# A change to a kernel

A Trainium2 kernel in raw Bass. Each change is traced through the code before it is run; then its result is given, and at the end why.

## The inputs

From the reference program:

~~~python
D_MODEL = 1024
BATCH = 1
SEQ = 512
DEPTH = 2
N_MIXERS = 2
EPS = 1e-6
SSM_EXPAND = 2
SSM_D_INNER = SSM_EXPAND * D_MODEL
SSM_HEAD_DIM = 64
SSM_HEADS = SSM_D_INNER // SSM_HEAD_DIM
SSM_GROUPS = 8
SSM_HEADS_PER_GROUP = SSM_HEADS // SSM_GROUPS
SSM_STATE = 128
SSM_CONV = 4
SSM_CHUNK = 128
SSM_BC_DIM = SSM_GROUPS * SSM_STATE
SSM_CONV_DIM = SSM_D_INNER + 2 * SSM_BC_DIM
SSM_IN_DIM = SSM_D_INNER + SSM_CONV_DIM + SSM_HEADS
ATT_HEAD_DIM = 64
ATT_Q_HEADS = D_MODEL // ATT_HEAD_DIM
ATT_KV_HEADS = 4
ATT_GQA = ATT_Q_HEADS // ATT_KV_HEADS
ATT_WIDTH = ATT_Q_HEADS * ATT_HEAD_DIM
ATT_KV_WIDTH = ATT_KV_HEADS * ATT_HEAD_DIM
ATT_IN_DIM = 2 * ATT_WIDTH + 2 * ATT_KV_WIDTH
WINDOW = 128
ATT_BLOCK = 128
ROPE_THETA = 500000.0
ROPE_DIM = ATT_HEAD_DIM // 4
N_SSM_LAYERS = (DEPTH + 1) // 2
N_ATT_LAYERS = DEPTH // 2
DEPTH_2 = 1
GDN_HEADS = 4
GDN_HEAD_DIM = 128
MLSTM_HEADS = 4
MLSTM_HEAD_DIM = 128
GDN_W = GDN_HEADS * GDN_HEAD_DIM
CONV_WIDTH = 4
GDN_CHUNK = 64
def setup_inputs(seed=0):
    out = dict(first_inputs(seed))
    for name, value in second_inputs(seed + 1).items():
        if name != "x":
            out[name + "_2"] = value
    return out
def setup_inputs(seed=0):
    import zlib
    import numpy as np
    out = dict(_drawn_inputs(seed))
    spreads = {}
    factors = {'att_sinks': 7.412,
     'norm_mix_w_2': 8.0,
     'gdn_norm_w_2': 22.122,
     'mlstm_i_bias_2': 41.374,
     'mlstm_norm_w_2': 64.0,
     'norm_xa_w_2': 22.646,
     'norm_mem_w_2': 22.414,
     'norm_ffn_w_2': 64.0,
     'peer_u_2': 2.676,
     'norm_final_w_2': 32.342}
    for name, (base, spread) in spreads.items():
        noise = np.random.default_rng([zlib.crc32(name.encode()), seed]).standard_normal(out[name].shape)
        drawn = base * np.exp(spread * noise) if base else spread * noise
        out[name] = __import__('jax').numpy.asarray(drawn.astype(out[name].dtype))
    for name, factor in factors.items():
        out[name] = (out[name] * factor).astype(out[name].dtype)
    return out
~~~

## The kernel

This version passes the check below. Parts that the changes do not touch are left out, as marked.

~~~python
from contextlib import ExitStack
import concourse.bass as bass
from concourse import mybir
F32 = mybir.dt.float32
F32R = mybir.dt.float32r
U32 = mybir.dt.uint32
I32 = mybir.dt.int32
ALU = mybir.AluOpType
ACT = mybir.ActivationFunctionType
AX = mybir.AxisListType
P = 128
SEQ = 512
TT = SEQ // P
D = 1024
DT = D // P
# ... lines 16 to 19 left out
DI = 2048
# ... lines 21 to 24 left out
XS_T, BC_T = DI // P, GROUPS * STATE // P
CM_T = XS_T + 2 * BC_T
# ... lines 27 to 40 left out
        self.eng, self.sem, self.n, self.turn = eng, sem, start, None
# ... lines 42 to 51 left out
        self.turn, self.n = (i, per, self.n), 0
# ... lines 53 to 55 left out
        self.turn, self.n = None, base + count * per
class Machine:
# ... lines 58 to 63 left out
        self.banks = [ctx.enter_context(nc.psum_tensor(f"bank{i}", [P, 512], F32)) for i in range(8)]
# ... lines 65 to 81 left out
        self.after = sb("after", [P, P])
# ... lines 83 to 95 left out
    def open_parts(self, scope):
        self.parts = scope.enter_context(self.nc.sbuf_tensor(f"w_parts_{self.unit}", [P, 2, 2, UNIT], F32R))
    def at(self, kb, name, shape, dtype=F32):
        return self.nc.alloc_sbuf_tensor_at(name, shape, dtype, offset=self.floor + int(kb * 1024))
    def place_parts(self):
        self.parts = self.at(PARTS_AT, f"w_parts_{self.unit}", [P, 2, 2, UNIT], F32R)
# ... lines 102 to 105 left out
    def row(self, name, width):
        return self.row_at(self.ins["row_at"][name], width)
    def row_at(self, at, width):
        r = self.ins["rows"]
        return bass.AP(tensor=r.tensor, offset=r.offset + at, ap=[[0, P], [1, width]])
# ... lines 111 to 130 left out
def split_weights(m, pool, n):
    u0 = m.split
    m.split += n
    zeros = m.zero[:, :].broadcast_to([P, UNIT])
    def four(i, first, fresh):
        for s in range(RING):
            pool.wait_ge(m.w_loaded[s], i * 16 + 16 * (first // RING + 1))
            pool.sem_inc(m.w_held, 1)
            if s >= 2 or not fresh:
                pool.wait_ge(m.w_used, i * RING + (first + s - 1))
                pool.sem_inc(m.w_held, 1)
            high, low = (m.parts[:, s % 2, x, :] for x in range(2))
            pool.tensor_tensor(high, m.ring[:, s, :], zeros, ALU.add).then_inc(m.w_high, 1)
            pool.wait_ge(m.w_high, i * RING + (first + s + 1))
            pool.sem_inc(m.w_held, 1)
            pool.tensor_tensor(low, m.ring[:, s, :], high, ALU.subtract).then_inc(m.w_split, 1)
    if u0 == 0:
        four(0, 0, True)
        u0, n = RING, n - RING
    with pool.Fori(0, n // RING) as i:
        four(i, u0, False)
def split_ahead(m, pool, n, parts=None, pause=None):
    for u in range(m.split, m.split + n):
        high, low = ((m.parts if parts is None else parts)[:, u % 2, x, :] for x in range(2))
        pool.wait_ge(m.w_loaded[u % RING], 16 * (u // RING + 1))
        if parts is None:
            pool.wait_ge(m.w_used, u - 1)
        pool.tensor_tensor(high, m.ring[:, u % RING, :], m.zero[:, :].broadcast_to([P, UNIT]), ALU.add).then_inc(m.w_high, 1)
        pool.wait_ge(m.w_high, u + 1)
        if pause is not None and u == m.split:
            pool.wait_ge(*pause)
        pool.tensor_tensor(low, m.ring[:, u % RING, :], high, ALU.subtract).then_inc(m.w_split, 1)
    m.split += n
PASSES = ((0, 0), (0, 1), (1, 0))
def columns_out(m, pe, n, rhs, width, free, free0, banks):
    u0 = m.unit
    m.unit += n
    with pe.Fori(0, n // RING) as i:
        for s in range(RING):
            pe.wait_ge(m.w_split, i * RING + (u0 + s + 1))
            pe.wait_ge(free, i * RING + (free0 + s))
            mm = column(m, pe, s, rhs, banks[s][:, 0:width])
            mm.then_inc(m.w_used, 1)
def column(m, pe, s, rhs, out, ready=None):
    for k in range(DT):
        if ready is not None:
            pe.wait_ge(ready, k + 1)
# ... lines 178 to 181 left out
def nothing(c, at):
    pass
def tokens_out(m, pe, chunks, kt, lhs, tiles, done, before_bank, bank_of, ready=None, after=nothing):
    for c in range(chunks):
        for kk in range(kt // 2):
            u = m.unit
            m.unit += 1
            pe.wait_ge(m.w_split, u + 1)
            if ready is not None and c == 0:
                pe.wait_ge(ready, 2 * kk + 2)
            for t in range(tiles):
                if kk == 0:
                    before_bank(c, t)
                for k in (2 * kk, 2 * kk + 1):
                    for a, b in PASSES:
                        mm = pe.matmul(bank_of(c, t)[:, :], lhs[a][:, k, t * P:(t + 1) * P],
                                       m.parts[:, u % 2, b, (k % 2) * 512:(k % 2 + 1) * 512],
                                       start=(k == 0 and (a, b) == PASSES[0]),
                                       stop=(k == kt - 1 and (a, b) == PASSES[-1]), skip_group_check=True)
                if kk == kt // 2 - 1:
                    if t < tiles - 1:
                        mm.then_inc(done, 1)
            mm.then_inc(m.w_used, 1)
            after(c, kk)
def wait_tokens(m, eng, u0, kt, tiles, done, c, t):
    if t < tiles - 1:
        eng.wait_ge(done, (tiles - 1) * c + t + 1)
    else:
        eng.wait_ge(m.w_used, u0 + (c + 1) * kt // 2)
class NormTurn:
    def __init__(self, m, c, name, src, turned, gain, tiles, width, banks, kb, kb_diag):
        self.m, self.src, self.turned = m, src, turned
        self.gain, self.tiles, self.width, self.banks = gain, tiles, width, banks
        self.diag = m.at(kb_diag, name + "_diag", [P, tiles, P])
        self.stat = m.at(kb_diag + 2, name + "_stat", [P, 3, tiles])
        self.squares = m.at(kb, name + "_squares", [P, tiles, width])
# ... lines 218 to 224 left out
    def vector(self, dve, step):
# ... lines 226 to 231 left out
        step(dve.tensor_scalar(st[:, 1, :], st[:, 0, :], 1.0 / self.width, EPS, ALU.mult, ALU.add))
# ... lines 233 to 240 left out
    def tensor(self, pe, ks):
        pe.wait_ge(self.diag_ready, self.tiles)
        for k in ks:
            if k >= len(self.banks):
                pe.wait_ge(self.turned_ready, k - len(self.banks) + 1)
            for t in range(self.tiles):
                mm = pe.matmul(self.banks[k % len(self.banks)][:, t * P:(t + 1) * P], self.src[:, t, k * P:(k + 1) * P],
                               self.diag[:, t, :], start=True, stop=True)
            mm.then_inc(self.turned_in_bank, 1)
    def scalar_turned(self, act):
        for k in range(self.width // P):
# ... lines 252 to 254 left out
    def vector_turned(self, dve):
        for k in range(self.width // P):
# ... lines 257 to 259 left out
class RootMean:
    def __init__(self, m, c, name, kb, pieces):
# ... lines 262 to 264 left out
        self.squared, self.mean_ready, self.ready = (m.sem(c, name + x) for x in ("_squared", "_mean", "_ready"))
# ... lines 266 to 280 left out
    def scalar(self, act):
        act.wait_ge(self.mean_ready, 1)
        act.activation(self.stat[:, 0, :], self.stat[:, 2, :], ACT.Sqrt).then_inc(self.ready, 1)
        act.wait_ge(self.ready, 1)
class RowOf:
    def __init__(self, m, c, name, kb, rms, bank):
        self.m, self.rms, self.bank = m, rms, bank
        self.diag = m.at(kb, name + "_diag", [P, TT, P])
        self.row = m.at(kb + 2, name + "_row", [P, SEQ])
        self.diag_ready, self.done = m.sem(c, name + "_diag"), m.sem(c, name + "_done")
    def vector_diag(self, dve):
        dve.wait_ge(self.rms.ready, 1)
        for t in range(TT):
            dve.tensor_scalar(self.diag[:, t, :], self.m.ident[:, :], self.rms.of(t), None, ALU.mult).then_inc(self.diag_ready, 1)
    def tensor(self, pe):
        pe.wait_ge(self.diag_ready, TT)
        for t in range(TT):
            mm = pe.matmul(self.bank[:, t * P:(t + 1) * P], self.m.ones[:, :], self.diag[:, t, :], start=True, stop=True)
        mm.then_inc(self.done, 1)
    def vector(self, dve, step):
        dve.wait_ge(self.done, 1)
        step(dve.tensor_copy(self.row[:, :], self.bank[:, :]))
class Turn:
    def __init__(self, m, c, name, src, h, gain, bank):
        self.m, self.src, self.h, self.gain, self.bank = m, src, h, gain, bank
        self.in_bank, self.high_ready, self.ready = (m.sem(c, name + x) for x in ("_in_bank", "_high", "_ready"))
    def tensor(self, pe, k, t):
        mm = pe.transpose(self.bank(k)[:, t * P:(t + 1) * P], self.src[:, t, k * P:(k + 1) * P], self.m.ident[:, :])
        if t == TT - 1:
            mm.then_inc(self.in_bank, 1)
    def scalar(self, act, k):
        act.wait_ge(self.in_bank, k + 1)
        act.activation(self.h[0][:, k, :], self.bank(k)[:, :], ACT.Copy, scale=self.gain(k)).then_inc(self.high_ready, 1)
    def vector(self, dve, k):
        dve.wait_ge(self.high_ready, k + 1)
# ... lines 316 to 321 stand in the diff
        self.out_done, self.added = m.sem(c, name + "_out_done"), m.sem(c, name + "_added")
        self.u0 = m.unit
        self.turn = Turn(m, c, name + "_turn", m.resid, h, gain, self.turn_bank)
    def bank_of(self, ch, t):
        return self.m.banks[(UPPER, LOWER)[ch] + t]
    def wait(self, eng, ch, t):
        wait_tokens(self.m, eng, self.u0, self.kt, TT, self.out_done, ch, t)
class PlainOut(Out):
    def __init__(self, m, c, name, kt, lhs, lhs_ready, h, gain, rms, junk):
        super().__init__(m, c, name, kt, lhs, lhs_ready, h, gain)
        self.rms, self.junk = rms, junk
    def turn_bank(self, k):
        return self.m.banks[UPPER + k % 4]
    def tensor(self, pe, before_bank=nothing, beside=nothing):
        def after(ch, kk):
            beside(ch, kk)
            if ch == 1 and kk < 2:
                pe.wait_ge(self.added, TT)
                for k in (2 * kk, 2 * kk + 1):
                    for t in range(TT):
                        self.turn.tensor(pe, k, t)
        tokens_out(self.m, pe, 2, self.kt, self.lhs, TT, self.out_done, before_bank, self.bank_of, self.lhs_ready, after)
        for t in range(TT):
            pe.wait_ge(self.added, TT + t + 1)
            for k in range(4, DT):
                if t == 0:
                    pe.wait_ge(self.turn.ready, k - 3)
                self.turn.tensor(pe, k, t)
    def vector(self, dve, step):
        for ch in range(2):
            for t in range(TT):
                self.wait(dve, ch, t)
                here = self.m.resid[:, t, ch * 512:(ch + 1) * 512]
                dve.tensor_tensor(here, here, self.bank_of(ch, t)[:, :], ALU.add).then_inc(self.added, 1)
# ... lines 356 to 373 left out
class NormedOut(Out):
    def __init__(self, m, c, name, kt, lhs, lhs_ready, h, gain, rms, y, junk, kb, post, extra=None):
        super().__init__(m, c, name, kt, lhs, lhs_ready, h, gain)
        self.rms, self.y, self.junk, self.extra = rms, y, junk, extra
# ... lines 378 to 381 left out
        self.gain_loaded, self.squared, self.mean_ready, self.rstd_ready = (m.sem(c, name + x) for x in
                                                                            ("_gain_loaded", "_squared", "_mean", "_rstd"))
    def turn_bank(self, k):
# ... lines 385 to 392 stand in the diff
                self.turn.tensor(pe, k, t)
    def vector(self, dve, step):
        st, y = self.stat, self.y
        dve.wait_ge(self.gain_loaded, 16)
        for ch in range(2):
            for t in range(TT):
                here = slice(ch * 512, (ch + 1) * 512)
                dve.wait_ge(self.squared, TT * ch + t + 1)
                last = dve.tensor_tensor(y[:, t, here], self.bank_of(ch, t)[:, :], self.gain_row[:, here], ALU.mult)
# ... lines 402 to 415 left out
    def scalar(self, act):
        for ch in range(2):
            for t in range(TT):
                self.wait(act, ch, t)
                act.activation(self.junk[:, t, ch * 512:(ch + 1) * 512], self.bank_of(ch, t)[:, :], ACT.Square,
# ... lines 421 to 452 left out
def mamba(m, mem_h):
    nc = m.nc
    with ExitStack() as c:
# ... lines 456 to 459 left out
        with ExitStack() as c2:
            conved = c2.enter_context(nc.sbuf_tensor("ssm_conved", [P, CM_T, SEQ], F32))
# ... lines 462 to 467 left out
def convolve(m, dve, step, tiles, u1, taps, bias, row, acc, silu_done, conv_done):
    tap_at = m.ins["col_at"][taps]
    dve.sem_inc(conv_done, 4)
    with dve.Fori(0, tiles // 4) as i:
        step.loop(i, 16)
        for b in range(4):
# ... lines 474 to 476 left out
            step(dve.tensor_tensor(bank, bank, row, ALU.mult))
# ... lines 478 to 483 left out
            for late in (1, 2):
                step(dve.scalar_tensor_tensor(half[:, late:], bank[:, 0:SEQ - late], tap(3 - late),
                                              half[:, late:], ALU.mult, ALU.add))
            dve.scalar_tensor_tensor(half[:, 3:], bank[:, 0:SEQ - 3], tap(0), half[:, 3:],
                                     ALU.mult, ALU.add).then_inc(conv_done, 1)
        step.end_loop(tiles // 4)
def silu_convolved(act, tiles, conved, acc, silu_done, conv_done):
    act.sem_inc(silu_done, 2)
    with act.Fori(0, tiles // 2) as i:
        for b in range(2):
            act.wait_ge(conv_done, i * 2 + (4 + b + 1))
# ... lines 495 to 500 left out
class SmallOut:
    def __init__(self, m, c, name, width, banks, kb):
        self.m, self.width, self.banks = m, width, banks
        self.w = m.at(kb, name + "_w", [P, DT, width])
        self.parts = m.at(kb + 1, name + "_w_parts", [P, 2, DT, width], F32R)
        self.narrow = m.at(kb + 3, name + "_narrow", [P, SEQ])
        self.loaded, self.split, self.done, self.copied = (m.sem(c, f"{name}_{n}") for n in
                                                           ("loaded", "split", "done", "copied"))
    def tensor(self, pe, h):
        wide, turned = self.banks
        pe.wait_ge(self.split, 2)
        for k in range(DT):
            for a, b in PASSES:
                mm = pe.matmul(wide[0:self.width, :], self.parts[:, a, k, :], h[b][:, k, :],
                               start=(k == 0 and (a, b) == PASSES[0]), stop=(k == DT - 1 and (a, b) == PASSES[-1]))
        mm.then_inc(self.done, 1)
        pe.wait_ge(self.copied, 1)
        for t in range(TT):
            mm = pe.transpose(turned[:, t * self.width:(t + 1) * self.width], self.narrow[0:self.width, t * P:(t + 1) * P],
                              self.m.ident[0:self.width, 0:self.width])
        mm.then_inc(self.done, 1)
    def scalar(self, act, dst, rms):
        act.wait_ge(self.done, 1)
        act.activation(self.narrow[0:self.width, :], self.banks[0][0:self.width, :], ACT.Copy).then_inc(self.copied, 1)
        act.wait_ge(self.done, 2)
        for t in range(TT):
            act.activation(dst[:, t, :], self.banks[1][:, t * self.width:(t + 1) * self.width], ACT.Copy, scale=rms.of(t))
def mamba_in(m, z_gate, conved, dt_raw, rows):
    nc, ins = m.nc, m.ins
    ZC = DI // 512
    with ExitStack() as c:
        sem = lambda n: m.sem(c, n)
        h = [m.at(H_AT + 16 * x, f"ssm_h_{y}", [P, DT, SEQ], F32R) for x, y in enumerate(("high", "low"))]
        m.place_parts()
# ... lines 535 to 541 stand in the diff
        junk = conved[:, 0:2 * TT, :].rearrange("p (t a) n -> p t (a n)", t=TT)
        u0 = m.unit
        u1 = u0 + 4 * ZC
        block = c.enter_context(nc.Block())
        @block.sync
        def _(sp):
# ... lines 548 to 553 left out
            for n, name in enumerate(("ssm_dt_bias", "ssm_a_log", "ssm_d")):
                sp.dma_start(rows[:, n, :], m.row(name, HEADS)).then_inc(rows_loaded, 16)
            stream_weights(m, sp, 4 * ZC + CM_T)
            sp.wait_ge(rows_loaded, 48)
        @block.gpsimd
        def _(pool):
            split_weights(m, pool, 4 * ZC + CM_T)
            split_small(pool, raw.w, raw.parts, raw.loaded, raw.split)
        @block.tensor
        def _(pe):
            for k in range(DT):
                if k % 2 == 0:
                    pe.wait_ge(m.x_loaded[k // 2], 16)
                if k >= 4:
                    pe.wait_ge(turn.ready, k - 3)
                for t in range(TT):
                    turn.tensor(pe, k, t)
            def before_bank(ch, t):
                if ch == 1 and t == 0:
# ... lines 573 to 582 stand in the diff
            step = m.steps(dve, m.dve_step)
            for k in range(DT):
                turn.vector(dve, k)
            rms.vector(dve, step)
            row.vector_diag(dve)
            row.vector(dve, step)
            convolve(m, dve, step, CM_T, u1, "ssm_conv_w", "ssm_conv_b", row.row[:, :], acc, silu_done, conv_done)
            m.keep(step)
        @block.scalar
        def _(act):
# ... lines 593 to 598 left out
            for ch in range(ZC):
                for t in range(TT):
                    wait_tokens(m, act, u0, DT, TT, z_done, ch, t)
                    act.activation(z_gate[:, t, ch * 512:(ch + 1) * 512], m.banks[4 * (ch % 2) + t][:, :],
                                   ACT.Silu, scale=rms.of(t)).then_inc(z_read, 1)
            silu_convolved(act, CM_T, conved, acc, silu_done, conv_done)
            raw.scalar(act, dt_raw, rms)
def mamba_scan(m, z_gate, conved, dt_raw, rows, xs):
    nc = m.nc
    GW = HPG * HD
    with ExitStack() as c:
# ... lines 610 to 619 left out
        with ExitStack() as cb:
# ... lines 621 to 632 left out
            bank_of = lambda j: turn_banks[j % len(turn_banks)]
# ... lines 634 to 637 left out
            def _(pe):
                for j in range(N_TURN):
# ... lines 640 to 642 left out
                    for t in range(TT):
                        mm = pe.transpose(bank_of(j)[:, t * P:(t + 1) * P], conved[:, j, t * P:(t + 1) * P], m.ident[:, :])
# ... lines 645 to 650 left out
            def _(dve):
                step = m.steps(dve, m.dve_step)
                def copies(first, last):
                    for j in range(first, last):
                        if dve_takes(j):
                            dve.wait_ge(turned, j + 1)
                            dve.tensor_copy(place(j), bank_of(j)[:, :].rearrange("p (t n) -> p t n", t=TT)).then_inc(by_dve, 1)
# ... lines 658 to 672 left out
            def _(act):
                step = m.steps(act, m.act_step)
                def copies(first, last):
                    for j in range(first, last):
                        if not dve_takes(j):
                            act.wait_ge(turned, j + 1)
                            act.activation(place(j), bank_of(j)[:, :].rearrange("p (t n) -> p t n", t=TT), ACT.Copy)\
# ... lines 680 to 828 left out
def mamba_out_attention_in(m, z_gate, mem_h):
    nc, ins = m.nc, m.ins
    qk, v, gate = (m.at(33, "att_qk", [P, TT, QW + KVW]), m.at(53, "att_v", [P, TT, KVW]), m.at(57, "att_gate", [P, TT, QW]))
    with ExitStack() as c:
        turned = [m.at(33 + 32 * x, f"ssm_y_{y}", [P, XS_T, SEQ], F32R) for x, y in enumerate(("high", "low"))]
        squares = m.at(H_AT, "ssm_gate_squares", [P, TT, DI])
        h = [m.at(H_AT + 16 * x, f"att_h_{y}", [P, DT, SEQ], F32R) for x, y in enumerate(("high", "low"))]
        m.place_parts()
        kt = XS_T
        sums, extra = m.at(97, "ssm_gate_sums", [P, TT]), m.at(97.0625, "ssm_gate_extra", [P, TT])
        summed = m.sem(c, "ssm_gate_summed")
        gturn = Turn(m, c, "ssm_gturn", z_gate, turned, lambda k: m.col("ssm_gate_norm", k), lambda k: m.banks[LOWER + k % 4])
        rms = RootMean(m, c, "att_norm", 97.25, 1)
        out = NormedOut(m, c, "ssm_o", kt, turned, gturn.ready, h, lambda k: m.col("pre_norm1", k), rms, z_gate[:, :, 0:D],
                        z_gate[:, :, D:], 98, "post_norm0", extra[:, :])
        project = AttentionIn(m, c, qk, v, gate, h, out.turn.ready, rms, m.unit + kt)
        mem = m.at(0, "xa_mem", [P, MT, D])
        mem_loaded = m.sem(c, "xa_mem_loaded")
        norm_m = NormTurn(m, c, "xa_mnorm", mem, mem_h, lambda k: m.col("norm_mem", k), MT, D, m.banks[LOWER:LOWER + 4], 24, 114)
        block = c.enter_context(nc.Block())
        @block.sync
        def _(sp):
            out.sync(sp)
            stream_weights(m, sp, kt)
            project.sync(sp)
        @block.gpsimd
        def _(pool):
            split_weights(m, pool, kt)
            split_ahead(m, pool, RING, pause=(out.added, TT))
# ... lines 858 to 869 stand in the diff
            step = m.steps(dve, m.dve_step)
            for k in range(kt):
                gturn.vector(dve, k)
# ... lines 873 to 881 left out
        def _(act):
            for k in range(kt):
                gturn.scalar(act, k)
# ... lines 885 to 895 left out
class PlainTurn:
    def __init__(self, m, c, name, src, turned, tiles, width, banks, gain=None):
        self.gain = gain
        self.m, self.src, self.turned, self.tiles, self.width, self.banks = m, src, turned, tiles, width, banks
# ... lines 900 to 902 left out
    def vector(self, dve, step):
        pass
    def scalar_sums(self, act):
# ... lines 906 to 913 stand in the diff
                mm = pe.transpose(self.banks[k % len(self.banks)][:, t * P:(t + 1) * P], self.src[:, t, k * P:(k + 1) * P],
                                  self.m.ident[:, :])
            mm.then_inc(self.turned_in_bank, 1)
    def scalar_turned(self, act):
        for k in range(self.width // P):
# ... lines 919 to 922 left out
    def vector_turned(self, dve):
        for k in range(self.width // P):
# ... lines 925 to 932 left out
def attention(m, qk, v, gate, mem_h):
    nc = m.nc
    turned = m.at(73, "att_turned", [P, (QW + KVW) // P, SEQ])
    attention_core(m, qk, v, gate, turned, mem_h)
    m.clear_signals()
class AttentionIn:
    CH = 5
    def __init__(self, m, c, qk, v, gate, h, h_ready, rms, u0):
        sem = lambda n: m.sem(c, n)
        self.m, self.qk, self.v, self.gate, self.h, self.h_ready, self.rms, self.u0 = m, qk, v, gate, h, h_ready, rms, u0
        self.units = self.CH * DT // 2
# ... lines 944 to 948 left out
        self.done, self.read, self.pos_loaded, self.sin_ready, self.ang_ready = (
            sem("att_in_done"), sem("att_in_read"), sem("att_pos_loaded"), sem("att_sin_ready"), sem("att_ang_ready"))
    def bank_of(self, ch, t):
        return self.m.banks[(UPPER, LOWER)[ch % 2] + t]
# ... lines 953 to 955 left out
    def tensor(self, pe, norm_m):
        def before_bank(ch, t):
            if ch == 0:
                pe.wait_ge(self.h_ready, max(2, t + 1))
            if ch >= 2:
                pe.wait_ge(self.read, TT * (ch - 2) + t + 1)
        def memory(ch, kk):
            if ch == self.CH - 1 and kk in (1, 2):
                pe.wait_ge(self.read, TT * (self.CH - 1))
                norm_m.tensor(pe, range(4 * kk - 4, 4 * kk))
        tokens_out(self.m, pe, self.CH, DT, self.h, TT, self.done, before_bank, self.bank_of, self.h_ready, memory)
    def scalar(self, act, norm_m):
# ... lines 968 to 970 left out
        for ch in range(self.CH):
            if ch == self.CH - 1:
                norm_m.scalar_turned(act)
            for t in range(TT):
                wait_tokens(self.m, act, self.u0, DT, TT, self.done, ch, t)
                bank, rstd = self.bank_of(ch, t), self.rms.of(t)
                if ch < 2:
                    act.activation(qk[:, t, ch * 512:(ch + 1) * 512], bank[:, :], ACT.Copy, scale=rstd).then_inc(self.read, 1)
                elif ch == 2:
                    act.activation(qk[:, t, QW:QW + KVW], bank[:, 0:KVW], ACT.Copy, scale=rstd)
                    act.activation(v[:, t, :], bank[:, KVW:2 * KVW], ACT.Copy, scale=rstd).then_inc(self.read, 1)
                else:
                    act.activation(gate[:, t, (ch - 3) * 512:(ch - 2) * 512], bank[:, :], ACT.Silu, scale=rstd)\
                       .then_inc(self.read, 1)
    def vector(self, dve, step):
# ... lines 986 to 1008 left out
        dve.wait_ge(self.read, 3 * TT)
# ... lines 1010 to 1021 left out
def attention_core(m, qk, v, gate, turned, mem_h):
# ... lines 1023 to 1025 left out
    with ExitStack() as c:
# ... lines 1027 to 1043 left out
        m.place_parts()
# ... lines 1045 to 1055 left out
        def _(sp):
            sp.dma_start(sinks[:, :], m.row("att_sinks", QH)).then_inc(sink_loaded, 16)
# ... lines 1058 to 1064 left out
        def _(pool):
            pool.memset(mask[:, :], 0.0).then_inc(mask_made, 1)
            pool.wait_ge(mask_made, 1)
            pool.affine_select(out=mask[:, 0:P], in_=mask[:, 0:P], compare_op=ALU.is_gt, fill=1e30, base=0,
                               pattern=[[1, P]], channel_multiplier=-1)
# ... lines 1070 to 1075 stand in the diff
                n, jj = units[u]
                if u >= 2:
                    pe.wait_ge(scores_read, u - 1)
                lo = lo_of(n)
# ... lines 1080 to 1190 left out
        def _(act):
# ... lines 1192 to 1203 left out
            for u in range(N):
# ... lines 1205 to 1218 left out
                if u in turn_after:
                    half, t = turn_after[u]
                    act.wait_ge(side_turned, 2 * half + t + 1)
# ... lines 1222 to 1228 stand in the diff
    nc = m.nc
    with ExitStack() as c:
        sb = lambda n, s, d=F32: c.enter_context(nc.sbuf_tensor(n, s, d))
        conved = sb("hyb_conved", [P, HC_T, SEQ])
# ... lines 1233 to 1247 left out
def attention_out_hybrid_in(m, qk, att_gate, conved, gate, v_one, small, rows):
    nc, ins = m.nc, m.ins
    with ExitStack() as c:
# ... lines 1251 to 1264 stand in the diff
        CH = 3
        u0 = m.unit + kt
        u1 = u0 + CH * DT // 2
        bank_of = lambda ch, t: m.banks[(UPPER, LOWER)[ch % 2] + t]
        block = c.enter_context(nc.Block())
        @block.sync
        def _(sp):
            out.sync(sp)
            sp.dma_start(raw.w[:, :, :], ins["hyb_w_small"]).then_inc(raw.loaded, 16)
            for n, name in enumerate(("gdn_dt_bias", "gdn_a_log", "mls_i_bias", "mls_f_bias")):
                sp.dma_start(rows[:, n, :], m.row(name, GH)).then_inc(rows_loaded, 16)
# ... lines 1276 to 1298 stand in the diff
            step = m.steps(dve, m.dve_step)
            turn.vector_turned(dve)
            out.vector(dve, step)
            row.vector_diag(dve)
            dve.memset(v_one[:, :, :, MD:MD + 1], 1.0)
            row.vector(dve, step)
            convolve(m, dve, step, HC_T, u1, "hyb_conv_w", None, row.row[:, :], acc, silu_done, conv_done)
# ... lines 1306 to 1308 left out
        def _(act):
            turn.scalar_turned(act)
            out.scalar(act)
            for ch in range(CH):
                for t in range(TT):
                    wait_tokens(m, act, u0, DT, TT, done, ch, t)
                    bank, rstd = bank_of(ch, t)[:, :], rms.of(t)
                    if ch == 0:
                        act.activation(gate[:, t, 0:512], bank, ACT.Silu, scale=rstd).then_inc(read, 1)
                    elif ch == 1:
                        act.activation(v_one[:, t, :, 0:MD], bank.rearrange("p (h d) -> p h d", h=MH), ACT.Copy, scale=rstd)\
                           .then_inc(read, 1)
                    else:
                        act.activation(gate[:, t, 512:], bank, ACT.Sigmoid, scale=rstd).then_inc(read, 1)
            silu_convolved(act, HC_T, conved, acc, silu_done, conv_done)
# ... lines 1324 to 1328 left out
def delta_net(m, c, conved, mixed, small, gates, rows, norm):
# ... lines 1330 to 1375 left out
    with ExitStack() as cb:
# ... lines 1377 to 1394 left out
        def bank_of(stage, ch):
# ... lines 1396 to 1398 left out
        def _(pe):
            mat = lambda X, ch: (lambda h: X[:, ch, h * P:(h + 1) * P])
            chunk = lambda X, ch: (lambda h: X[:, h, ch * P:(ch + 1) * P])
            def turn(bank, of, done):
                for n in range(4):
                    mm = pe.transpose(bank[:, n * P:(n + 1) * P], of(n), m.ident[:, :])
                mm.then_inc(done, 1)
            def four(bank, lhs, rhs, done):
                for h in range(GH):
                    mm = pe.matmul(bank[:, h * P:(h + 1) * P], lhs(h), rhs(h), start=True, stop=True)
                mm.then_inc(done, 1)
# ... lines 1410 to 1437 left out
            for stage, (lhs, rhs, _outs) in enumerate(inversion):
# ... lines 1439 to 1446 left out
                for ch in range(TT):
# ... lines 1448 to 1453 left out
                    four(bank_of(stage, ch), mat(lhs, ch), mat(rhs, ch), pe_done)
            pe.wait_ge(inputs_ready, 1)
            for ch in range(TT):
                pe.wait_ge(bank_read, TT * (LAST - 1) + ch + 1)
                four(bank_of(LAST, ch), lambda h: k_in[:, ch, h, :], mat(W3, ch), pe_done)
            pe.wait_ge(inputs_ready, 2)
            for ch in range(TT):
                pe.wait_ge(bank_read, TT * LAST + ch + 1)
                four(bank_of(LAST + 1, ch), mat(W3, ch), lambda h: v_tok[:, ch, h, :], pe_done)
# ... lines 1463 to 1504 left out
        def _(dve):
# ... lines 1506 to 1550 left out
            def result(stage, ch):
                dve.wait_ge(pe_done, TT * stage + ch + 1)
                return bank_of(stage, ch)[:, :]
# ... lines 1554 to 1850 left out
def mlstm(m, c, conved, mixed, v_one, gates, norm):
# ... lines 1852 to 1860 left out
    with ExitStack() as cb:
# ... lines 1862 to 1951 left out
                if t + 2 < TT:
                    weigh(t + 2)
                norm.scalar_rstd(act, 1, tile(t), t + 2)
# ... lines 1955 to 1960 stand in the diff
            for t in range(TT):
                norm.gpsimd_gate(pool, t)
            for t in range(TT - 1):
# ... lines 1964 to 2018 left out
def hybrid_out_cross_in(m, mixed, gate, conved):
    nc, ins = m.nc, m.ins
    q_ch, k_ch, v_tok = m.at(0, "xa_q", [P, DT, SEQ]), m.at(81, "xa_k", [P, DT, MEM]), m.at(56, "xa_v", [P, MT, D])
    with ExitStack() as c:
# ... lines 2023 to 2029 stand in the diff
        out = PlainOut(m, c, "hyb_o", DT, turned, turn.turned_ready, h, lambda k: m.col("norm_xa", k), rms, gate)
        q_copied, kept_loaded = sem("xa_q_copied"), sem("xa_kept_loaded")
        u_q = m.unit + DT
        block = c.enter_context(nc.Block())
        @block.sync
        def _(sp):
            sp.dma_start(v_tok[:, :, :].rearrange("p t d -> p (t d)"), m.kept[0]).then_inc(kept_loaded, 16)
            sp.dma_start(k_ch[:, :, :].rearrange("p k n -> p (k n)"), m.kept[1]).then_inc(kept_loaded, 16)
            stream_weights(m, sp, 2 * DT)
# ... lines 2039 to 2049 stand in the diff
                    pe.wait_ge(q_copied, k - 3)
                column(m, pe, m.unit % RING, h, m.banks[LOWER + k % 4][:, :], out.turn.ready if k == 0 else None)\
                    .then_inc(m.w_used, 1)
# ... lines 2053 to 2060 left out
        def _(act):
            turn.scalar_turned(act)
            out.scalar(act)
            for k in range(DT):
                act.wait_ge(m.w_used, u_q + k + 1)
                act.activation(q_ch[:, k, :], m.banks[LOWER + k % 4][:, :], ACT.Copy).then_inc(q_copied, 1)
    return q_ch, k_ch, v_tok, rms
def cross_attention(m, q_ch, k_ch, v_tok, rms):
    o_ch = [m.at(90 + 16 * x, f"xa_o_{y}", [P, DT, SEQ], F32R) for x, y in enumerate(("high", "low"))]
# ... lines 2070 to 2072 left out
def cross_core(m, q_ch, k_ch, v_tok, o_ch, rms):
# ... lines 2074 to 2079 left out
    m.place_parts()
    with ExitStack() as c:
        sem = lambda n: m.sem(c, n)
        p = m.at(16, "xa_p", [P, 2, 2, MEM])
        pt = m.at(20, "xa_pt", [P, XH, MT, SEQ])
# ... lines 2085 to 2087 left out
        scores_done, max_ready, exp_done, p_ready, turned, turn_read, out_done = (
# ... lines 2089 to 2092 left out
        def _(pool):
            pool.wait_ge(exp_done, N)
            split_ahead(m, pool, AHEAD)
        @block.tensor
        def _(pe):
            def out(j):
# ... lines 2099 to 2101 left out
                mm.then_inc(out_done, 1)
# ... lines 2103 to 2155 left out
        def _(act):
            def high(j):
                act.wait_ge(out_done, j + 1)
# ... lines 2159 to 2198 left out
def row_of(j):
    def row(n):
        return n % FIRST_ROWS if n < SWITCH else (n - SWITCH + FIRST_ROWS) % ROWS
    return row(j), sum(row(n) == row(j) for n in range(j))
# ... lines 2203 to 2328 left out
class PairMean(RootMean):
# ... lines 2330 to 2335 left out
    def scalar(self, act, pair):
        here = slice(2 * pair, 2 * pair + 2)
        act.wait_ge(self.mean_ready, pair + 1)
        act.activation(self.stat[:, 0, here], self.stat[:, 2, here], ACT.Sqrt).then_inc(self.ready, 1)
        act.wait_ge(self.ready, pair + 1)
class PairOut(Out):
    def __init__(self, m, c, name, lhs, h, gain, rms, junk):
        super().__init__(m, c, name, DT, lhs, None, h, gain)
        self.rms, self.junk = rms, junk
# ... lines 2345 to 2349 left out
    def gpsimd(self, pool):
        m = self.m
        for u in range(self.u0 + AHEAD, self.u0 + DT):
# ... lines 2353 to 2359 left out
    def tensor_unit(self, pe, ch, kk, tiles):
        m = self.m
        u = self.u0 + 4 * ch + kk
        pe.wait_ge(m.w_split, u + 1)
        for t in tiles:
            for k in (2 * kk, 2 * kk + 1):
                for a, b in PASSES:
                    mm = pe.matmul(self.bank_of(ch, t)[:, :], self.lhs[a][:, k, t * P:(t + 1) * P],
# ... lines 2368 to 2370 left out
            if kk == 3 and t < TT - 1:
                mm.then_inc(self.out_done, 1)
            if t == TT - 1:
                mm.then_inc(m.w_used, 1)
    def tensor_front(self, pe):
        for kk in range(4):
            self.tensor_unit(pe, 0, kk, range(TT))
        for kk in range(4):
            self.tensor_unit(pe, 1, kk, (0, 1))
            if kk < 2:
                pe.wait_ge(self.added, TT)
                for k in (2 * kk, 2 * kk + 1):
# ... lines 2383 to 2385 left out
    def tensor_turn(self, pe, pair):
        for k in range(4, DT):
            if k == 4:
                pe.wait_ge(self.added, TT + 2 * pair + 2)
            if pair == 0:
                pe.wait_ge(self.turn.ready, k - 3)
# ... lines 2392 to 2394 left out
    def add(self, dve, ch, t):
        self.wait(dve, ch, t)
        here = self.m.resid[:, t, ch * 512:(ch + 1) * 512]
        dve.tensor_tensor(here, here, self.bank_of(ch, t)[:, :], ALU.add).then_inc(self.added, 1)
# ... lines 2399 to 2431 left out
class Queries:
    def __init__(self, m, c, h, rms, out, choice):
        sem = lambda n: m.sem(c, n)
        self.m, self.h, self.rms, self.out, self.choice = m, h, rms, out, choice
        self.keys = m.at(40, "peer_keys", [P, HP, KEYS])
        self.q = m.at(48, "peer_q", [P, 2, SEQ])
# ... lines 2438 to 2459 left out
    def tensor_half(self, pe, x, back):
# ... lines 2461 to 2464 left out
        for k in range(DT):
            if x == 0 and k >= 4:
                pe.wait_ge(self.out.pair_ready, 4 * back + k - 3)
            elif x == 0 and not back:
                pe.wait_ge(self.out.turn.ready, k + 1)
# ... lines 2470 to 2492 left out
        to = self.choice.sc_back if back else self.choice.sc_front
# ... lines 2494 to 2530 left out
def peer(m, o_ch):
    nc, ins = m.nc, m.ins
    with ExitStack() as c:
# ... lines 2534 to 2537 left out
        h = [m.at(H_AT + 16 * x, f"peer_h_{y}", [P, DT, SEQ], F32R) for x, y in enumerate(("high", "low"))]
        gain = [m.at(kb, f"peer_gain{n}", [P, D]) for n, kb in enumerate((8, 154))]
        rms = PairMean(m, c, "peer_norm", 31, 2)
# ... lines 2541 to 2549 left out
        def _(sp):
            stream_weights(m, sp, DT)
            sp.dma_start(gain[0][:, :], m.row("norm_ffn", D)).then_inc(gain_loaded, 16)
# ... lines 2553 to 2555 left out
            sp.dma_start(gain[1][:, :], m.row("norm_ffn", D)).then_inc(gain_loaded, 16)
# ... lines 2557 to 2559 left out
        def _(pool):
# ... lines 2561 to 2568 left out
            for j in range(TT * SLOTS):
                if x < HP and j == 2 * column_step(x) - 1:
                    split_ahead(m, pool, 1)
# ... lines 2572 to 2582 left out
        def _(pe):
# ... lines 2584 to 2591 left out
            for kk in range(1, 4):
                out.tensor_unit(pe, 1, kk, (2, 3))
# ... lines 2594 to 2650 left out
        def _(dve):
# ... lines 2652 to 2673 left out
            dve.wait_ge(rms.ready, 1)
# ... lines 2675 to 2683 left out
            for what, n, at in work:
# ... lines 2685 to 2692 left out
                elif what == "tokens":
                    dve.wait_ge(gain_loaded, 32)
                    dve.wait_ge(rms.ready, 2)
# ... lines 2696 to 2702 left out
class Experts:
# ... lines 2704 to 2724 left out
    def sync(self, sp):
        sp.dma_start(self.gain, self.m.row("norm_final", D)).then_inc(self.gain_loaded, 16)
# ... lines 2727 to 2730 left out
    def gpsimd(self, pool, j):
        t, slot = slot_of(j)
        row, _ = row_of(j)
# ... lines 2734 to 2737 left out
        pool.indirect_dma_start(self.rows[row][:, :], None, self.m.ins["peer_uv"],
                                bass.IndirectOffsetOnAxis(ap=self.choice.ids[:, t, slot:slot + 1], axis=0))\
            .then_inc(self.loaded[row], 16)
    def vector(self, dve, step):
# ... lines 2742 to 2753 left out
        if h < ROUNDS:
            for r in range(GROUP):
                j = h * GROUP + r
                row, use = row_of(j)
                dve.wait_ge(self.loaded[row], 16 * (use + 1))
                mine = self.rows[row][:, 0:D]
# ... lines 2760 to 2798 left out
    def tensor(self, pe):
        h = self.pe_at
        self.pe_at += 1
        if not 1 <= h <= ROUNDS:
            return
        for r in range(GROUP):
            j = (h - 1) * GROUP + r
            t, slot = slot_of(j)
            row, _ = row_of(j)
            pe.wait_ge(self.diag_ready, j + 1)
            for half in range(2):
                mm = pe.matmul(self.m.banks[2 * t + half][:, :], self.diag[:, j % (2 * GROUP), :],
                               self.rows[row][:, D + half * 512:D + (half + 1) * 512],
                               start=(slot == 0), stop=(slot == SLOTS - 1), skip_group_check=True)
            mm.then_inc(self.row_used, 1)
def column_units(w):
    import numpy as np
    kt, n = w.shape[0] // P, w.shape[1] // P
    return np.ascontiguousarray(w.reshape(kt, P, n, P).transpose(2, 1, 0, 3)).reshape(n, P, kt * P)
def token_units(w):
    import numpy as np
    kt, n = w.shape[0] // P, w.shape[1] // 512
    return np.ascontiguousarray(w.reshape(kt // 2, 2, P, n, 512).transpose(3, 0, 2, 1, 4)).reshape(n * kt // 2, P, UNIT)
def lay_out(a):
    import numpy as np
    units, col, row = [], [], []
# ... lines 2825 to 2828 left out
    def add_row(name, v):
        row_at[name] = sum(x.shape[0] for x in row)
        row.append(v.reshape(-1))
# ... lines 2832 to 2836 left out
    units += [token_units(w[:, 0:DI]), column_units(w[:, DI:DI + CM_T * P])]
    arrays = {"ssm_w_dt": w[:, DI + CM_T * P:].reshape(DT, P, HEADS).transpose(1, 0, 2)}
# ... lines 2839 to 2881 left out
    arrays["x"] = a["x"].reshape(SEQ, D)
    arrays["weights"] = np.concatenate(units)
    arrays["cols"] = np.concatenate(col, axis=1)
    arrays["rows"] = np.concatenate(row)[None, :]
# ... lines 2886 to 2893 left out
        q_ch, k_ch, v_tok, rms = hybrid(m, qk, gate)
# ... lines 2895 to 2897 left out
def kernel(**inputs):
# ... lines 2899 to 2908 left out
    out = nc.dram_tensor("out_0", (SEQ, D), F32, kind="ExternalOutput").ap()
# ... lines 2910 to 2912 left out
~~~

## The check

Each version is built for the chip and then run in the instruction-level simulator with its race detector on. The run must end, and the outputs must be finite and agree with the reference within bounds. A version can fail by a data race, a semaphore race, a deadlock, NaN or inf, wrong values, a read of memory that it has not written, or a refusal by the build. The simulator fills memory that was never written with NaN and refuses most reads of bytes that still belong to an earlier tile.

## Change 1, to the kernel above

~~~diff
--- before.py
+++ after.py
@@ -316,6 +316,7 @@
         dve.scalar_tensor_tensor(self.h[1][:, k, :], self.bank(k)[:, :], self.gain(k), self.h[0][:, k, :],
                                  ALU.mult, ALU.subtract).then_inc(self.ready, 1)
 LOWER, UPPER = 0, 4
+AHEAD = 2
 class Out:
     def __init__(self, m, c, name, kt, lhs, lhs_ready, h, gain):
         self.m, self.kt, self.lhs, self.lhs_ready = m, kt, lhs, lhs_ready
@@ -385,8 +386,8 @@
         return self.m.banks[(UPPER + k) % 8]
     def sync(self, sp):
         sp.dma_start(self.gain_row[:, :], self.m.row(self.post, D)).then_inc(self.gain_loaded, 16)
-    def tensor(self, pe, before_bank=nothing):
-        tokens_out(self.m, pe, 2, self.kt, self.lhs, TT, self.out_done, before_bank, self.bank_of, self.lhs_ready)
+    def tensor(self, pe, before_bank=nothing, beside=nothing):
+        tokens_out(self.m, pe, 2, self.kt, self.lhs, TT, self.out_done, before_bank, self.bank_of, self.lhs_ready, beside)
         for t in range(TT):
             pe.wait_ge(self.added, t + 1)
             for k in range(DT):
@@ -535,7 +536,7 @@
         raw = SmallOut(m, c, "ssm_dt_in", HEADS, m.banks[4:6], 97)
         acc = m.at(102, "ssm_acc", [P, 2, SEQ])
         rms = RootMean(m, c, "ssm_norm", 110, 1)
-        row = RowOf(m, c, "ssm_rstd", 111, rms, m.banks[6])
+        row = RowOf(m, c, "ssm_rstd", 111, rms, m.banks[LOWER + 3])
         turn = Turn(m, c, "ssm_turn", m.resid, h, lambda k: m.col("pre_norm0", k), lambda k: m.banks[UPPER + k % 4])
         z_done, z_read, rows_loaded = sem("ssm_z_done"), sem("ssm_z_read"), sem("ssm_rows_loaded")
         conv_done, silu_done = sem("ssm_conv_done"), sem("ssm_silu_done")
@@ -573,10 +574,13 @@
                     pe.wait_ge(turn.ready, DT)
                 if ch >= 2:
                     pe.wait_ge(z_read, 4 * (ch - 2) + t + 1)
-            tokens_out(m, pe, ZC, DT, h, TT, z_done, before_bank, lambda ch, t: m.banks[4 * (ch % 2) + t], turn.ready)
+            def spread_scale(ch, kk):
+                if ch == ZC - 1 and kk == 1:
+                    pe.wait_ge(z_read, 4 * (ZC - 1))
+                    row.tensor(pe)
+            tokens_out(m, pe, ZC, DT, h, TT, z_done, before_bank, lambda ch, t: m.banks[4 * (ch % 2) + t], turn.ready, spread_scale)
+            columns_out(m, pe, CM_T, h, SEQ, conv_done, 1, m.banks[0:4])
             pe.wait_ge(z_read, 4 * ZC)
-            row.tensor(pe)
-            columns_out(m, pe, CM_T, h, SEQ, conv_done, 1, m.banks[0:4])
             raw.tensor(pe, h)
         @block.vector
         def _(dve):
@@ -858,12 +862,18 @@
             split_weights(m, pool, project.units - RING)
         @block.tensor
         def _(pe):
-            for k in range(kt):
-                if k >= 4:
-                    pe.wait_ge(gturn.ready, k - 3)
-                for t in range(TT):
-                    gturn.tensor(pe, k, t)
-            out.tensor(pe)
+            def turn_gated(ks):
+                for k in ks:
+                    if k >= 4:
+                        pe.wait_ge(gturn.ready, k - 3)
+                    for t in range(TT):
+                        gturn.tensor(pe, k, t)
+            def beside(ch, kk):
+                if ch == 0 and kk < kt // 2 - TURNED_FIRST // 2:
+                    turn_gated(range(2 * kk + TURNED_FIRST, 2 * kk + TURNED_FIRST + 2))
+            TURNED_FIRST = 8
+            turn_gated(range(TURNED_FIRST))
+            out.tensor(pe, beside=beside)
             project.tensor(pe, norm_m)
         @block.vector
         def _(dve):
@@ -906,8 +916,8 @@
         pass
     def scalar_rstd(self, act):
         pass
-    def tensor(self, pe):
-        for k in range(self.width // P):
+    def tensor(self, pe, ks):
+        for k in ks:
             if k >= len(self.banks):
                 pe.wait_ge(self.turned_ready, k - len(self.banks) + 1)
             for t in range(self.tiles):
@@ -1070,6 +1080,7 @@
             pool.affine_select(out=mask[:, P:], in_=mask[:, P:], compare_op=ALU.is_ge, fill=1e30, base=0,
                                pattern=[[-1, P]], channel_multiplier=1).then_inc(mask_made, 1)
             split_weights(m, pool, N)
+            split_ahead(m, pool, AHEAD)
         @block.tensor
         def _(pe):
             def scores(u):
@@ -1222,7 +1233,6 @@
                     act.activation(mem_v[:, t, half * 512:(half + 1) * 512], side[:, :], ACT.Copy).then_inc(side_copied, 1)
             turned_copy(N - 1)
 MT = MEM // P
-AHEAD = 2
 HC_T = 3 * GH + 2 * MH
 NL = 2 * GH
 def hybrid(m, qk, gate):
@@ -1251,14 +1261,13 @@
         sem = lambda n: m.sem(c, n)
         parts = [m.at(73 + 16 * x, f"att_turned_{y}", [P, DT, SEQ], F32R) for x, y in enumerate(("high", "low"))]
         h = [m.at(H_AT + 16 * x, f"hyb_h_{y}", [P, DT, SEQ], F32R) for x, y in enumerate(("high", "low"))]
-        m.place_parts()
         kt = DT
         turn = PlainTurn(m, c, "att_oturn", att_gate, parts, TT, QW, m.banks[LOWER:LOWER + 4])
         rms = RootMean(m, c, "hyb_norm", 105, 1)
         out = NormedOut(m, c, "att_o", kt, parts, turn.turned_ready, h, lambda k: m.col("norm_mix", k), rms, qk[:, :, 0:D],
                         conved[:, 0:8, :].rearrange("p (t a) n -> p t (a n)", t=TT), 106, "post_norm1")
         raw = SmallOut(m, c, "hyb_small_in", 16, m.banks[4:6], 110.5)
-        row = RowOf(m, c, "hyb_rstd", 116, rms, m.banks[6])
+        row = RowOf(m, c, "hyb_rstd", 116, rms, m.banks[LOWER + 3])
         acc = m.at(73, "hyb_acc", [P, 2, SEQ])
         done, read, rows_loaded = sem("hyb_in_done"), sem("hyb_in_read"), sem("hyb_rows_loaded")
         conv_done, silu_done = sem("hyb_conv_done"), sem("hyb_silu_done")
@@ -1276,23 +1285,26 @@
             stream_weights(m, sp, kt + CH * DT // 2 + HC_T)
         @block.gpsimd
         def _(pool):
-            split_weights(m, pool, kt)
+            split_ahead(m, pool, kt - AHEAD)
             split_ahead(m, pool, RING, pause=(out.added, TT))
             split_small(pool, raw.w, raw.parts, raw.loaded, raw.split)
             split_weights(m, pool, CH * DT // 2 + HC_T - RING)
         @block.tensor
         def _(pe):
-            turn.tensor(pe)
-            out.tensor(pe)
+            turn.tensor(pe, range(4))
+            out.tensor(pe, beside=lambda ch, kk: turn.tensor(pe, (2 * kk + 4, 2 * kk + 5)) if ch == 0 and kk < 2 else None)
             def before_bank(ch, t):
                 if ch == 0:
                     pe.wait_ge(out.turn.ready, max(2, t + 1))
                 if ch >= 2:
                     pe.wait_ge(read, TT * (ch - 2) + t + 1)
-            tokens_out(m, pe, CH, DT, h, TT, done, before_bank, bank_of, out.turn.ready)
+            def spread_scale(ch, kk):
+                if ch == CH - 1 and kk == 1:
+                    pe.wait_ge(read, TT * (CH - 1))
+                    row.tensor(pe)
+            tokens_out(m, pe, CH, DT, h, TT, done, before_bank, bank_of, out.turn.ready, spread_scale)
+            columns_out(m, pe, HC_T, h, SEQ, conv_done, 1, m.banks[0:4])
             pe.wait_ge(read, TT * CH)
-            row.tensor(pe)
-            columns_out(m, pe, HC_T, h, SEQ, conv_done, 1, m.banks[0:4])
             raw.tensor(pe, h)
         @block.vector
         def _(dve):
@@ -1955,6 +1967,7 @@
         @block.gpsimd
         def _(pool):
             step = m.steps(pool, m.pool_step)
+            split_ahead(m, pool, AHEAD)
             for ch in range(TT):
                 pool.wait_ge(fade_ready, ch + 1)
                 pool.tensor_tensor(fade[:, ch, :, :], fade[:, ch, :, :], again(m.upto[:, :], MH), ALU.mult).then_inc(low_ready, 1)
@@ -2023,7 +2036,6 @@
         sem = lambda n: m.sem(c, n)
         turned = [m.at(90 + 16 * x, f"hyb_turned_{y}", [P, DT, SEQ], F32R) for x, y in enumerate(("high", "low"))]
         h = [m.at(H_AT + 16 * x, f"xa_h_{y}", [P, DT, SEQ], F32R) for x, y in enumerate(("high", "low"))]
-        m.place_parts()
         rms = RootMean(m, c, "xa_norm", 89, 2)
         turn = PlainTurn(m, c, "hyb_hturn", mixed[:, :, :, :].rearrange("p t h d -> p t (h d)"), turned, TT, D,
                          m.banks[LOWER:LOWER + 4], lambda k: m.col("hyb_gains", k))
@@ -2039,11 +2051,12 @@
             sp.wait_ge(kept_loaded, 32)
         @block.gpsimd
         def _(pool):
-            split_weights(m, pool, 2 * DT)
+            split_ahead(m, pool, DT - AHEAD)
+            split_weights(m, pool, DT)
         @block.tensor
         def _(pe):
-            turn.tensor(pe)
-            out.tensor(pe)
+            turn.tensor(pe, range(4))
+            out.tensor(pe, beside=lambda ch, kk: turn.tensor(pe, (2 * kk + 4, 2 * kk + 5)) if ch == 0 and kk < 2 else None)
             for k in range(DT):
                 pe.wait_ge(m.w_split, m.unit + 1)
                 if k >= 4:
~~~

### Trace

1. Hunks in order.
 - `AHEAD = 2` moves up, and its old definition is deleted.
 - `NormedOut.tensor` gains `beside`, passed to `tokens_out` as `after`.
 - `mamba_in`: the `RowOf` bank goes from `banks[6]` to bank 3. `row.tensor` moves inside chunk 3 at kk 1. The `z_read` wait for 16 moves behind `columns_out`.
 - `mamba_out_attention_in`: 8 gated turns come first, the other 8 beside chunk 0.
 - `PlainTurn.tensor` takes `ks`.
 - `attention_core`: the pool adds `split_ahead(AHEAD)`.
 - `attention_out_hybrid_in`: `place_parts` is removed, the row bank becomes 3, the pool splits `kt - AHEAD`, turns run beside chunk 0, and the row spread moves.
 - `mlstm`: the pool adds `split_ahead(AHEAD)`.
 - `hybrid_out_cross_in`: `place_parts` is removed, the pool splits `DT - AHEAD` then `DT`, and turns run beside chunk 0.

2. `mamba_in`, bank 3. ZC = 2048/512 = 4. Chunks use `m.banks[4 * (ch % 2) + t]`: chunk 2 is in banks 0 to 3, chunk 3 in banks 4 to 7. The spread waits `z_read >= 12`, which ACT reaches after reading chunks 0, 1 and 2, so bank 3 has no reader left. The chunk 3 sums are open in banks 4 to 7. By the Trainium skill's PSUM page, a starting matmul clears written-bits only in its own 2 KiB bank, so a start in bank 3 spares them.

3. Can PE wait for ever there? Chunk 2's last tile needs `w_used` at u0+12, already issued at that point. `row.tensor` also needs `diag_ready` = 4, from `vector_diag` after `rms.ready`. ACT must compute that root before its first z read, which uses `rms.of(t)`. DVE needs only `turn` and `rms` before it. No cycle.

4. Does `columns_out` overwrite bank 3 before `row.vector` has copied it? Column s = 3 writes bank 3 on `conv_done >= 4`, and s = 0 needs 1. The first increments are `dve.sem_inc(conv_done, 4)` in `convolve`, placed after `step(dve.tensor_copy(self.row[:, :], self.bank[:, :]))`. A sequencer increment alone is not a completion signal, so closure rests on `step` waiting. Its body is left out, but the code depends on that in `step(dve.tensor_tensor(bank, bank, row, ALU.mult))`, followed by reads of the same bank. Trip 1, s = 0 needs 5, one finished tile. The last trip (CM_T = 32, i = 7, s = 3) needs 32, and 4 + 28 finished tiles supply it.

5. Removing the 16-wait ahead of the columns: banks 0 to 3 were covered by 12. Banks 4 to 7 may still be read by ACT, but columns avoid them. `raw` uses banks 4 and 5, and the 16-wait still stands before `raw.tensor`. `convolve` can start earlier, yet `acc` is at 102 to 106 KiB, away from the row at 111, and `silu_done` paces it.

6. Gated turns, kt = 16. The first call runs k = 0..7. `beside` runs for kk < 8 - 4 = 4: kk 0 gives 8, 9; kk 1 gives 10, 11; kk 3 gives 14, 15. All sixteen occur once. Matmuls at kk wait `gturn.ready >= 2kk+2`: kk 3 needs 8, kk 4 needs 10 (turned after kk 0), kk 7 needs 16 (turned after kk 3). Turn k = 8 waits for 5, which frees bank 0 from k = 4. Turns use banks 0 to 3, chunk 0 banks 4 to 7. Chunk 1 enters banks 0 to 3 only after the 16-wait at kk 7. `TURNED_FIRST` is assigned before the closure is called.

7. `junk` and `y` are slices of `z_gate`, the source of those late transposes. Could the Square write hit a column not yet transposed? ACT writes after `out_done`, incremented at kk = 7, and the last transpose is issued after kk 3. The TensorE page says matmuls start and complete in program order, so the reads are over. The hazard does not exist.

8. `PlainTurn` with kt = 8: k 0..3 first, then (4,5) after kk 0 and (6,7) after kk 1. kk 2 needs ready 6, kk 3 needs 8. Turn 4 waits 1, turn 7 waits 4. Chunk 1 enters banks 0 to 3 after ready 8. Both printed callers pass `ks`, and `NormTurn` took it already. `PlainOut` already had `beside`; its own turns begin at chunk 1 in the upper banks after `added >= 4`.

9. Hybrid row bank: CH = 3, chunk 1 in banks 0 to 3, chunk 2 in banks 4 to 7. The wait `read >= 8` covers chunks 0 and 1, so bank 3 is free. DVE reaches `vector_diag` after `out.vector`, which needs nothing from chunk 2. `acc` at 73 to 77 overlays `parts`, but `convolve` comes after `row.done`, which PE signals after every read of `parts` by `out`. The `read >= 12` wait still precedes `raw.tensor` in banks 4 and 5.

10. Split counts. `four` hardwires slots 0 to 3, so `m.split` must be a multiple of 4 on entering `split_weights`. Relative to the aligned end of `attention_core`: +2, +6 = 8, +4 = 12, then `split_weights`; aligned. After the hybrid projections: +2 in `mlstm`, +6 = 8, then `split_weights(DT)`; aligned. Totals match: 2 + 6 + 4 + (12 + 20 - 4) = 40 = kt 8 + 12 + 20, and 2 + 6 + 8 = 16 = 2·DT.

11. Reuse of the two part slots: `split_ahead` waits `w_used >= u - 1`, so unit u-2 has been consumed. For the first early unit u, only units u-2 and u-1 of the core may still occupy parts; u needs u-1 uses, and the next needs u. PE supplies both without touching u. PE's later `w_split >= u+1` is met by finished subtracts.

12. Are the early units in the ring? `stream_weights` is left out. The unchanged `cross_core` splits AHEAD units of the next phase by the same call, which fits a stream that keeps the ring filled past its block, but does not prove it for these sites.

13. `attention` calls `m.clear_signals()` after the core. If it cleared `w_split` or `w_high`, the lead of 2 would be lost. The body is left out. The parts names carry `self.unit`, and ring counts already run absolute across phases, so no printed line shows a reset.

14. Parts memory. `attention_core` calls `place_parts`, and the next phase reads the same handle. No printed buffer there shares the name. In `mlstm` the handle is still that tensor at `PARTS_AT`. Whether an `mlstm` buffer covers those bytes is in left-out lines. `hybrid_out_cross_in` had parts at the same offset beside `mixed` and `gate`, so those live buffers are clear of it.

15. Weighing: the bank moves and interleaved turns close on counts. The riskiest new access is the early write of `m.parts` in `mlstm`; slot order closes through `pool.wait_ge(m.w_used, u - 1)`, while space depends on unseen placement. No printed line produces a fault, so a pass is forecast.

Verdict before the run: it passes the check (chance of passing: 76 in 100).

### Result

The version passed the check. It also gave the right result on a Trainium2 chip.

## Why change 1 passed

A near version read memory that it had not written, or went out of bounds:

~~~text
RuntimeError: Attempt to read data for sbuf tensor w_parts_100_5931 (id: 91) accessed memory that's potentially conflicting with
  - w_parts_84_4476 (line 99, 
~~~

From that version to this one:

~~~diff
--- before.py
+++ after.py
@@ -1262,5 +1262,4 @@
         parts = [m.at(73 + 16 * x, f"att_turned_{y}", [P, DT, SEQ], F32R) for x, y in enumerate(("high", "low"))]
         h = [m.at(H_AT + 16 * x, f"hyb_h_{y}", [P, DT, SEQ], F32R) for x, y in enumerate(("high", "low"))]
-        m.place_parts()
         kt = DT
         turn = PlainTurn(m, c, "att_oturn", att_gate, parts, TT, QW, m.banks[LOWER:LOWER + 4])
@@ -2038,5 +2037,4 @@
         turned = [m.at(90 + 16 * x, f"hyb_turned_{y}", [P, DT, SEQ], F32R) for x, y in enumerate(("high", "low"))]
         h = [m.at(H_AT + 16 * x, f"xa_h_{y}", [P, DT, SEQ], F32R) for x, y in enumerate(("high", "low"))]
-        m.place_parts()
         rms = RootMean(m, c, "xa_norm", 89, 2)
         turn = PlainTurn(m, c, "hyb_hturn", mixed[:, :, :, :].rearrange("p t h d -> p t (h d)"), turned, TT, D,
~~~

The risky spot is the hand-over of the early units. The pool ends `attention_core` with `split_ahead(m, pool, AHEAD)` and writes units 100 and 101 through `m.parts`. That handle was named when `m.unit` was 48 + 16 + 20 = 84, hence `w_parts_84`. The next phase's PE reads those units through `m.parts`. With `m.place_parts()` removed from `attention_out_hybrid_in`, reader and writer use one tensor.

The near version kept that call. It allocated `w_parts_100` at the same `PARTS_AT`, so PE's first read went through a tensor in which those units had not been written. The message reports exactly this: a read of `w_parts_100_5931` conflicting with `w_parts_84_4476`. That the bytes read are the early high and low parts is likely; the message names no instruction. The rule, that bytes belong to the tensor that wrote them, comes from the message and the check's description.

The second removal, in `hybrid_out_cross_in`, serves the same purpose for the units split in `mlstm`. The near version stopped before reaching it, so a failure there alone is not run.

Slot reuse is kept by `pool.wait_ge(m.w_used, u - 1)`. The near version's outcome on a chip is not run; both names cover the same address. This version's chip result was right.

The trace in hindsight. The forecast was right. Step 14 decided it: "the next phase reads the same handle". It stated the fact but not why it matters: a read of the same bytes through a second placement under a new name would be refused. Step 15 then ranked the `mlstm` write riskiest, while the near version failed at the earlier hand-over from `attention_core`.

Recounts hold: 40 and 16 units, `conv_done` 5 and 32, `z_read` 12.

Steps 4, 12, 13 and 14 rested on left-out lines: the body of `step`, `stream_weights`, `clear_signals` and the `mlstm` placements. Step 12 leaned on `cross_core` as an analogy. The pass and the chip result settle these doubts for this version.

To carry over. When a change moves part of a producer's work into the previous phase, check that no allocation between the early write and its read makes the reader use a new name for the same bytes, and that the reuse wait still counts across the boundary.
